# A change to a kernel

A Trainium2 kernel in Tile. Each change is traced through the code before it is run; then its result is given, and at the end why.

## The inputs

From the reference program:

~~~python
D_MODEL = 1024
BATCH = 1
SEQ = 128
DEPTH = 2
DEC_BATCH = 1
DEC_SEQ = 512
PAST_LEN = 128
GRID_W = 64
N_MIXERS = 2
N_CONV_LAYERS = (DEPTH + 1) // 2
N_SSD_LAYERS = DEPTH // 2
CONV_WIDTH = 2 * D_MODEL
CONV_K = 31
SSD_INNER = 2 * D_MODEL
SSD_HEAD_DIM = 64
SSD_HEADS = SSD_INNER // SSD_HEAD_DIM
SSD_GROUPS = 4
D_STATE = 128
SSD_CONV_K = 5
CHUNK = 128
XBC_DIM = SSD_INNER + 2 * SSD_GROUPS * D_STATE
SSD_PROJ_DIM = SSD_INNER + XBC_DIM + 2 * SSD_HEADS
EPS = 1e-6
kernel_name = 'conv_ssd_hybrid_diffusion_step'
_drawn_inputs = setup_inputs
def setup_inputs(seed: int = 0) -> dict:
    key = jax.random.key(seed)
    ks = jax.random.split(key, 32)
    f32 = jnp.float32
    nc, ns = N_CONV_LAYERS, N_SSD_LAYERS
    def nrm(k, shape, s):
        return jax.random.normal(k, shape, f32) * s
    def dt_bias(k):
        dt = jnp.exp(jax.random.uniform(k, (ns, SSD_HEADS), f32, math.log(1e-3), math.log(1e-1)))
        return dt + jnp.log(-jnp.expm1(-dt))
    state_shape = (DEC_BATCH, ns, SSD_HEADS, SSD_HEAD_DIM, D_STATE)
    return {
        'x_prompt': nrm(ks[0], (BATCH, SEQ, D_MODEL), 1.0),
        'x_sample': nrm(ks[1], (DEC_BATCH, DEC_SEQ, D_MODEL), 1.0),
        'state_fwd': nrm(ks[2], state_shape, 0.5),
        'state_bwd': nrm(ks[3], state_shape, 0.5),
        'c': nrm(ks[4], (DEC_BATCH, D_MODEL), 1.0),
        'c_ctx': nrm(ks[5], (D_MODEL,), 1.0),
        'ada_w': nrm(ks[6], (DEPTH, D_MODEL, 3 * D_MODEL), 0.5 * D_MODEL ** -0.5),
        'ada_b': nrm(ks[7], (DEPTH, 3 * D_MODEL), 0.02),
        'norm_g': 1.0 + nrm(ks[8], (DEPTH, D_MODEL), 0.1),
        'conv_w_in': nrm(ks[9], (nc, D_MODEL, 3 * CONV_WIDTH), D_MODEL ** -0.5),
        'conv_b_in': nrm(ks[10], (nc, 3 * CONV_WIDTH), 0.02),
        'conv_w_dw': nrm(ks[11], (nc, CONV_K, CONV_WIDTH), CONV_K ** -0.5),
        'conv_b_dw': nrm(ks[12], (nc, CONV_WIDTH), 0.02),
        'conv_ln_g': 1.0 + nrm(ks[13], (nc, CONV_WIDTH), 0.1),
        'conv_ln_b': nrm(ks[14], (nc, CONV_WIDTH), 0.02),
        'conv_w_out': nrm(ks[15], (nc, CONV_WIDTH, D_MODEL), CONV_WIDTH ** -0.5),
        'ssd_w_in': nrm(ks[16], (ns, D_MODEL, SSD_PROJ_DIM), D_MODEL ** -0.5),
        'ssd_w_conv': nrm(ks[17], (ns, SSD_CONV_K, XBC_DIM), SSD_CONV_K ** -0.5),
        'ssd_b_conv': nrm(ks[18], (ns, XBC_DIM), 0.02),
        'ssd_dt_bias_f': dt_bias(ks[19]),
        'ssd_dt_bias_b': dt_bias(ks[20]),
        'ssd_a_log_f': jnp.log(jax.random.uniform(ks[21], (ns, SSD_HEADS), f32, 1.0, 16.0)),
        'ssd_a_log_b': jnp.log(jax.random.uniform(ks[22], (ns, SSD_HEADS), f32, 1.0, 16.0)),
        'ssd_d': 1.0 + nrm(ks[23], (ns, SSD_HEADS), 0.1),
        'ssd_norm_g': 1.0 + nrm(ks[24], (ns, SSD_INNER), 0.1),
        'ssd_w_out': nrm(ks[25], (ns, SSD_INNER, D_MODEL), SSD_INNER ** -0.5),
        'final_norm_g': 1.0 + nrm(ks[26], (D_MODEL,), 0.1),
    }
def setup_inputs(seed=0):
    import zlib
    import numpy as np
    out = dict(_drawn_inputs(seed))
    spreads = {}
    factors = {'conv_b_in': 8.0, 'conv_b_dw': 6.715, 'conv_ln_b': 8.0, 'ssd_d': 5.682}
    for name, (base, spread) in spreads.items():
        noise = np.random.default_rng([zlib.crc32(name.encode()), seed]).standard_normal(out[name].shape)
        drawn = base * np.exp(spread * noise) if base else spread * noise
        out[name] = jnp.asarray(drawn.astype(out[name].dtype))
    for name, factor in factors.items():
        out[name] = (out[name] * factor).astype(out[name].dtype)
    return out
~~~

## The kernel

This version passes the check below. Parts that the changes do not touch are left out, as marked.

~~~python
from contextlib import ExitStack
import concourse.bass as bass
import concourse.tile as tile
from concourse import mybir
from concourse._compat import with_exitstack
F32 = mybir.dt.float32
F32R = mybir.dt.float32r
I32 = mybir.dt.int32
AF = mybir.ActivationFunctionType
ALU = mybir.AluOpType
P = 128
NT = 640
NP = 128
HN = 320
KD = 8
EPS = 1e-6
CK = 31
NH = 32
NG = 4
PW = 642
_C = {}
# ... lines 22 to 34 left out
def trunk(ctx: ExitStack, tc: tile.TileContext, a: dict):
    nc = tc.nc
    PSUM = bass.MemoryType.PSUM
    gp = ctx.enter_context(tc.tile_pool(name="gp", bufs=1))
    dr = ctx.enter_context(tc.tile_pool(name="dr", bufs=1, space=bass.MemoryType.DRAM))
    V, S, G, T = nc.vector, nc.scalar, nc.gpsimd, nc.tensor
# ... lines 41 to 43 left out
    def c(name, i=0, n=1):
        o = _C[name][0] + i
        if o >= NCST:
            return cst0[0][:, o - NCST : o - NCST + n]
        return cst[:, o : o + n]
    eye = c("eye", 0, 128)
    ones = gp.tile([P, P], F32, name="ones")
    V.memset(ones, 1.0)
    junk = gp.tile([P, 1], F32, name="junk1")
    epsb = gp.tile([P, 1], F32, name="epsb")
# ... lines 54 to 56 left out
        x.append(gp.tile([P, NT], F32, name=f"x{k}"))
    def split_w(src, n, sub, pool=gp, bufs=(2, 3, 3)):
        wf = pool.tile([P, 1024], F32, tag="wf", bufs=bufs[0], name="wf")
        nc.sync.dma_start(out=wf[:, :n], in_=src)
        wh = pool.tile([P, 1024], F32R, tag="wh", bufs=bufs[1], name="wh")
        S.copy(out=wh[:, :n], in_=wf[:, :n])
        wl = pool.tile([P, 1024], F32R, tag="wl", bufs=bufs[2], name="wl")
        sub.tensor_sub(out=wl[:, :n], in0=wf[:, :n], in1=wh[:, :n].bitcast(F32))
        return wh, wl
# ... lines 66 to 69 left out
    S.activation(out=scz[:, :, 0:2], in_=c("cond", 0, 16).rearrange("p (k c) -> p k c", c=2), func=AF.Silu)
    S.activation(out=junk, in_=scz[:, 0, 0:1], func=AF.Sqrt, scale=0.0, bias=epsb)
# ... lines 72 to 77 left out
        ws = []
# ... lines 79 to 83 left out
    def ada_products(ws, ps, busy=None):
# ... lines 85 to 91 left out
        S.copy(out=row, in_=ps[:, 0:256])
# ... lines 93 to 96 left out
    def ada_bias(l, b, ps, act=False):
# ... lines 98 to 102 left out
    def ada_block(l, b, ws, ps, busy=None):
# ... lines 104 to 107 left out
        S.activation(out=gsc[l][:, k, :], in_=mod[l][:, k, 1], func=AF.Identity, scale=c(f"ng{l}", k), bias=c(f"ng{l}", k))
    EVEN = ((0, HN, 0), (HN, NT, 0))
    ODD = ((0, 384, 0), (384, NT, 128))
    def dense(ps, wh, wl, wcol, hi, lo, first, last, banks=EVEN):
        ws, wls = wh[:, wcol : wcol + 128], wl[:, wcol : wcol + 128]
# ... lines 113 to 115 left out
    def dense_all(ps, wh, wl, tiles, wofs, banks=EVEN):
        nk = len(tiles)
        for b, (t0, t1, at) in enumerate(banks):
            for k, (hi, lo) in enumerate(tiles):
                ws, wls = wh[:, wofs[k] : wofs[k] + 128], wl[:, wofs[k] : wofs[k] + 128]
                for n, (w, t) in enumerate(((ws, hi), (ws, lo), (wls, hi))):
                    T.matmul(ps[:, b, at : at + t1 - t0], lhsT=w, rhs=t[:, t0:t1], start=k == 0 and n == 0, stop=k == nk - 1 and n == 2)
    SEGS = ((0, slice(0, 64)), (1, slice(64, HN)))
    def halves(t):
        return t.rearrange("p (b n) -> p b n", b=2)
    def gated_residual(l, m, ps):
        for cd, sl in SEGS:
            xv = halves(x[m])[:, :, sl]
            V.scalar_tensor_tensor(out=xv, in0=ps[:, :, sl], scalar=gain(l, m, cd), in1=xv, op0=ALU.mult, op1=ALU.add)
    FIVE = tuple((ch * 128, 128) for ch in range(5))
    def column_sums(ps, tiles, parts=FIVE):
        for i, (t0, nt) in enumerate(parts):
# ... lines 133 to 135 left out
    def spread(ps, col, parts=FIVE):
        for i, (t0, nt) in enumerate(parts):
            last = T.matmul(ps[:, t0 : t0 + nt], lhsT=col[0:nt, i : i + 1].broadcast_to([nt, P]), rhs=eye[0:nt, 0:nt], start=True, stop=True)
        return ps[:, 0 : parts[-1][0] + parts[-1][1]], last
    QN = 160
# ... lines 141 to 145 left out
        S.activation(out=r, in_=ps, func=AF.Sqrt, scale=1.0 / n, bias=epsb)
        V.reciprocal(out=r, in_=r)
# ... lines 148 to 152 left out
    def hbuf(name, dt=F32R):
        return gp.tile([P, NT], dt, tag="hT", bufs=16, name=name)
    def modulate(l, k, t, o, sub=V, act=False):
        hi, lo = hbuf("h_hi"), hbuf("h_lo")
        for cd, sl in SEGS:
# ... lines 158 to 165 left out
        sub.tensor_sub(out=lo, in0=o, in1=hi.bitcast(F32))
        return hi, lo
    def keep_order(begun):
        prev = {}
        for ins in nc.cur_bb.bb.instructions[begun:]:
            e = str(ins.engine)
            if e in prev:
                tc.add_manual_dep(ins, prev[e], mybir.DependencyInfo(mybir.DependencyClass.NoSync, mybir.DependencyReason.DATA), reason="order")
# ... lines 174 to 178 left out
    def mm(name):
        return pp.tile([P, 2, 512], F32, tag="mm", bufs=2, name=name)
    tm_ctx = ctx.enter_context(ExitStack())
    tmp = tm_ctx.enter_context(tc.tile_pool(name="tm", bufs=1))
    cst0.append(tmp.tile([P, NCST0], F32, name="cst0"))
    px_ctx = ExitStack()
    px = px_ctx.enter_context(tc.tile_pool(name="xps", bufs=1, space=PSUM))
    with tc.tile_pool(name="sp", bufs=1) as sp, tc.tile_pool(name="sps", bufs=1, space=PSUM) as sps:
        def stt(name):
            return sp.tile([P, NT], F32, tag="st", bufs=11, name=name)
# ... lines 189 to 201 left out
        with tc.high_priority(offset=1000):
            for k in range(KD):
                sq = stt("rms_sq")
# ... lines 205 to 209 left out
        S.activation(out=junk, in_=rs0[:, 0:1], func=AF.Sigmoid)
# ... lines 211 to 223 left out
    with tc.tile_pool(name="l0", bufs=1) as lp:
        def cs(name, dt=F32):
            return lp.tile([P, NT], dt, tag="cs", bufs=32, name=name)
# ... lines 227 to 230 left out
        order = [1]
# ... lines 232 to 238 left out
        def in_tile(mt):
            while len(ahead) < 2 and order:
                m = order.pop(0)
                ahead.append((m, split_w(a["w_in1"][m], 1024, G)))
            m, (wh, wl) = ahead.pop(0)
            assert m == mt
            ps = mm(f"u{mt}_")
            dense_all(ps, wh, wl, h, [k * 128 for k in range(KD)])
            return ps
# ... lines 248 to 263 left out
        def rows(t):
            return t.rearrange("p (r w) -> p r w", w=64)
        def conv(items, npool, final=False):
            order = sorted((t for t in range(CK) if t != 15), key=lambda t: -abs(t - 15))
# ... lines 268 to 273 left out
            for tap in taps:
                d = tap - 15
                lo, hi = max(0, -d), min(64, 64 - d)
                for (i, v), acc in zip(items, accs):
                    V.scalar_tensor_tensor(out=rows(acc)[:, :, lo:hi], in0=rows(v)[:, :, lo + d : hi + d], scalar=w_dw(i, tap), in1=rows(acc)[:, :, lo:hi], op0=ALU.mult, op1=ALU.add)
            for (i, v), acc in zip(items, accs):
# ... lines 280 to 285 left out
                ea = e[:, :, :]
# ... lines 287 to 296 left out
                for tap in late:
                    d = tap - 15
                    lo, hi = max(0, -d), min(64, 64 - d)
# ... lines 300 to 310 left out
        def ln_sums(i, ps):
            sq = tmp.tile([P, NT], F32, tag="tm", bufs=2, name="sq")
# ... lines 313 to 320 left out
        def side(i):
            ps = mm("side")
            row = None
            if loaded:
                l, b, ws = loaded.pop(0)
# ... lines 326 to 337 left out
        def gated(i):
# ... lines 339 to 342 left out
            bias = turned(sd, psa)
            item = gate(i, sg, psa)
            bias()
            return item
        def z_tile(j):
            ps = in_tile(32 + j)
            sz[j] = cs(f"sz{j}")
            S.activation(out=halves(sz[j]), in_=ps[:, :, 0:HN], func=AF.Silu, bias=c("b_in", 32 + j))
# ... lines 351 to 383 left out
        for i in range(LAG, 16):
            sq = tmp.tile([P, NT], F32, tag="tm", bufs=2, name="sq")
# ... lines 386 to 393 left out
        def then(ins):
            if todo:
                tc.add_manual_dep(ins.ins, todo[-1].ins.name, mybir.DependencyInfo(mybir.DependencyClass.NoSync, mybir.DependencyReason.DATA), reason="order")
            todo.append(ins)
        with tc.high_priority(offset=1000):
            V.tensor_add(out=ssum, in0=ssum, in1=pst[:, :, 0:QN])
            mq, rq = mr[:, 0], mr[:, 1]
# ... lines 401 to 415 left out
        yh, yl, scaled = [], [], []
# ... lines 417 to 422 left out
        def gate_z(i):
            then(V.tensor_mul(out=sz[i], in0=scaled[i], in1=sz[i]))
            hi = cs("y_hi", F32R) if i < 9 else hbuf("y_hi")
            S.copy(out=hi, in_=sz[i])
            lo = cs("y_lo", F32R)
# ... lines 428 to 439 left out
        S.activation(out=junk, in_=yh[15][:, 0:1].bitcast(F32), func=AF.Sqrt, scale=0.0, bias=epsb)
# ... lines 441 to 444 left out
        sqs = []
        for pi, (m0, nm) in enumerate(((0, 2), (2, 4), (6, 2))):
# ... lines 447 to 449 left out
            for kp in range(8):
                wh, wl = w_next()
# ... lines 452 to 454 left out
            for j in range(nm):
                m = m0 + j
                gated_residual(0, m, pss[j])
                sq = cs("rms_sq")
                S.activation(out=sq, in_=x[m], func=AF.Square)
                if m == 0:
                    acc = sq
                elif m < 6:
                    V.tensor_add(out=acc, in0=acc, in1=sq)
                else:
                    sqs.append(sq)
        wfirst = [split_w(w, 1024, V) for w in (a["w_dt"], a["w_xbc"][0], a["w_xbc"][1])]
        pgs = []
        def gates(n):
            for _ in range(n):
                if not pgs or len(pgs[-1][1]) == 2:
                    pgs.append((mo("ada"), []))
                l, b, ws = loaded.pop(0)
                pgs[-1][1].append((l, b, ada_products(ws, pgs[-1][0][:, len(pgs[-1][1]), :])))
        rps = mm("rps")
        gates(2)
        quarter_sums(rps[:, 0, HN : HN + QN], acc, True, False)
        for n, sq in enumerate(sqs):
            quarter_sums(rps[:, 0, HN : HN + QN], sq, False, n == 1)
        gates(2)
        rs1 = quarter_spread(rps, quarter_rstd(rps[:, 0, HN : HN + QN], 1024, lambda name: lp.tile([P, QN], F32, name=name)))
        for ps, blocks in pgs:
            for n, (l, b, row) in enumerate(blocks):
                ada_turn(row, ps[:, n, 256:260])
                ada_bias(l, b, ps[:, n, 256:260])
        first = [mm("dt"), mm("xs"), mo("xs")]
        h = []
        xr = []
        for k in range(KD):
            xr.append(cs("xr"))
            V.tensor_mul(out=halves(xr[k]), in0=halves(x[k]), in1=rs1)
            h.append(modulate(1, k, xr[k], cs("modo"), V, k % 2 == 1))
            for ps, (wh, wl) in zip(first, wfirst):
                dense(ps, wh, wl, k * 128, *h[k], k == 0, k == 7, ODD)
    tm_ctx.close()
    ap_ctx.close()
    l1_ctx = ctx.enter_context(ExitStack())
    lp = l1_ctx.enter_context(tc.tile_pool(name="l1", bufs=1))
    if True:
        def t2k(name):
# ... lines 500 to 510 stand in the diff
            G.memset(t[:, 0:2], 0.0)
            G.memset(t[:, 130:132], 0.0)
            G.memset(t[:, 644:646], 0.0)
            up.append(t)
        nup = [0]
        def evacuate(ps):
            u = up[nup[0] % 2]
            nup[0] += 1
            S.copy(out=u[:, 2:130], in_=ps[:, 0, 0:NP])
            S.copy(out=halves(u[:, 132:644]), in_=ps[:, :, 128:384])
            return u
        msk = lp.tile([P, P], I32, name="msk")
        nc.sync.dma_start(out=msk, in_=a["msk"])
        colt = [lp.tile([P, 5, P], F32, name=f"cols{n}") for n in (1, 2)]
        cols1, cols2 = ([t[:, ch, :] for ch in range(5)] for t in colt)
        decb = lp.tile([P, P, 3], F32, name="decb")
        acd = dr.tile([P, 384], F32, name="acd")
        decd = dr.tile([P, 3], F32, name="decd")
        def at(back, ch, h):
            return 64 * back + 32 * (ch // 3) + h, ch % 3 * 128
        def tr(name):
            return lp.tile([P, NT], F32, tag="yhl", bufs=8, name=name)[:, 0:384]
        def chunks(t):
            return t.rearrange("p (c l) -> p c l", l=128)
        xr, rp, e, q, t, u, v, one = (tr(n) for n in ("xr", "rp", "e", "q", "t", "u", "v", "one"))
        G.memset(xr, 0.0)
        G.memset(one, 1.0)
        G.memset(chunks(one)[0:64, :, 0:1], 0.0)
        G.memset(chunks(one)[64:128, :, 127:128], 0.0)
        with tc.high_priority(offset=1000):
            an = lp.tile([P, 1], F32, name="an")
            S.activation(out=an, in_=c("alog"), func=AF.Exp)
            pdt = first[0]
            for r in (0, 64):
                S.activation(out=xr[r : r + 32, :], in_=pdt[r : r + 32, 0, 0:384], func=AF.Identity, bias=c("dtb")[r : r + 32, :])
                V.tensor_scalar(out=xr[r + 32 : r + 64, 0:256], in0=pdt[r + 32 : r + 64, 1, 128:384], scalar1=c("dtb")[r + 32 : r + 64, :], scalar2=None, op0=ALU.add)
        ready = {j: evacuate(first[1 + j]) for j in range(2)}
        pa_ctx.close()
        pq = ctx.enter_context(tc.tile_pool(name="l1ps", bufs=1, space=PSUM))
        def time_steps():
            V.scalar_tensor_tensor(out=e, in0=xr, scalar=-1.0, in1=xr, op0=ALU.mult, op1=ALU.min)
            S.activation(out=e, in_=e, func=AF.Exp)
            V.tensor_scalar(out=rp, in0=xr, scalar1=0.0, scalar2=None, op0=ALU.max)
            S.activation(out=v, in_=rp, func=AF.Exp, scale=-1.0)
            V.tensor_scalar(out=q, in0=e, scalar1=2.0, scalar2=None, op0=ALU.add)
            V.reciprocal(out=q, in_=q)
            V.tensor_mul(out=t, in0=e, in1=q)
            V.tensor_mul(out=t, in0=t, in1=t)
            V.tensor_scalar(out=u, in0=t, scalar1=1.0 / 17, scalar2=None, op0=ALU.mult)
            for n in (15, 13, 11, 9, 7, 5, 3):
                V.scalar_tensor_tensor(out=u, in0=u, scalar=1.0 / n, in1=t, op0=ALU.add, op1=ALU.mult)
            V.tensor_scalar(out=u, in0=u, scalar1=1.0, scalar2=2.0, op0=ALU.add, op1=ALU.mult)
            V.tensor_mul(out=q, in0=q, in1=u)
            V.tensor_mul(out=v, in0=v, in1=q)
            V.tensor_add(out=v, in0=v, in1=rp)
            S.activation(out=v, in_=v, func=AF.Ln)
            V.tensor_mul(out=e, in0=e, in1=q)
            V.tensor_add(out=e, in0=e, in1=rp)
            V.tensor_scalar(out=q, in0=e, scalar1=an, scalar2=-1.0, op0=ALU.mult, op1=ALU.mult)
            ac = rp
            V.tensor_tensor_scan(out=ac[0:64, :], data0=one[0:64, :], data1=q[0:64, :], initial=0.0, op0=ALU.mult, op1=ALU.add)
            V.tensor_tensor_scan(out=ac[64:128, ::-1], data0=one[64:128, ::-1], data1=q[64:128, ::-1], initial=0.0, op0=ALU.mult, op1=ALU.add)
            nc.sync.dma_start(out=acd, in_=ac)
            V.tensor_sub(out=chunks(t)[0:64], in0=chunks(ac)[0:64, :, 127:128].broadcast_to([64, 3, 128]), in1=chunks(ac)[0:64])
            V.tensor_sub(out=chunks(t)[64:128], in0=chunks(ac)[64:128, :, 0:1].broadcast_to([64, 3, 128]), in1=chunks(ac)[64:128])
            V.scalar_tensor_tensor(out=v, in0=xr, scalar=0.0, in1=v, op0=ALU.min, op1=ALU.add)
            V.tensor_sub(out=v, in0=ac, in1=v)
            ea = u
            S.activation(out=ea, in_=ac, func=AF.Exp)
            S.activation(out=t, in_=t, func=AF.Exp)
            V.tensor_mul(out=t, in0=t, in1=e)
            de = lp.tile([P, 3], F32, name="de")
            V.tensor_copy(out=de[0:64, :], in_=chunks(ea)[0:64, :, 127])
# ... lines 584 to 657 stand in the diff
                ch = 4 - step if back else 1 + step
                nx = ch - 1 if back else ch + 1
                ps = chunk_state(ch, back)
                st[nx] = lp.tile([P, 512], F32, tag="st", bufs=6, name="stn")
                r, col = at(back, ch, o8)
# ... lines 663 to 814 stand in the diff
            if mp < 3:
                wh, wl = split_w(a["w_out2"][3, mp], 1024, V)
                for k in range(4):
                    w[k, mp] = wh[:, k * 256 : k * 256 + 256], wl[:, k * 256 : k * 256 + 256]
                continue
            wf = gp.tile([P, 1024], F32, tag="wf", bufs=2, name="wf")
            nc.sync.dma_start(out=wf, in_=a["w_out2"][3, mp])
            for kp in range(2):
                wh, wl = hbuf("wh3")[:, 0:512], hbuf("wl3")[:, 0:512]
                S.copy(out=wh, in_=wf[:, kp * 512 : kp * 512 + 512])
                V.tensor_sub(out=wl, in0=wf[:, kp * 512 : kp * 512 + 512], in1=wh.bitcast(F32))
                for k in range(2):
                    w[2 * kp + k, mp] = wh[:, k * 256 : k * 256 + 256], wl[:, k * 256 : k * 256 + 256]
        parts = ((0, 128), (128, 128), (256, 64))
        for b in (1, 0):
            tok = slice(b * HN, b * HN + HN)
            acc = lp.tile([P, HN], F32, tag="xs", bufs=3, name="acc")
            for m in range(KD):
                ps = mm("o2")[:, 0, 0:HN]
                for k in range(4):
                    wh, wl = (z[:, m % 2 * 128 : m % 2 * 128 + 128] for z in w[k, m // 2])
                    for n, (wt, t) in enumerate(((wh, yh[k]), (wh, yl[k]), (wl, yh[k]))):
                        T.matmul(ps, lhsT=wt, rhs=t[:, tok], start=k == 0 and n == 0, stop=k == 3 and n == 2)
                for cd, sl in SEGS:
                    xv = x[m][:, tok][:, sl]
                    V.scalar_tensor_tensor(out=xv, in0=ps[:, sl], scalar=gain(1, m, cd), in1=xv, op0=ALU.mult, op1=ALU.add)
                if m == 0:
                    S.activation(out=acc, in_=x[m][:, tok], func=AF.Square)
                else:
                    sq = lp.tile([P, HN], F32, tag="xs", bufs=3, name="sq")
                    S.activation(out=sq, in_=x[m][:, tok], func=AF.Square)
                    if m < KD - 1:
                        V.tensor_add(out=acc, in0=acc, in1=sq)
            ps = pq.tile([P, 512], F32, tag="b", bufs=3, name="rps")
            column_sums(ps[:, 384:387], [acc, sq], parts)
# ... lines 850 to 853 left out
            rs, _ = spread(ps, rc, parts)
            for k in range(KD):
                o = lp.tile([P, 512], F32, tag="st", bufs=6, name="fo")[:, 0:HN]
                V.scalar_tensor_tensor(out=o, in0=x[k][:, tok], scalar=c("fg", k), in1=rs, op0=ALU.mult, op1=ALU.mult)
                nc.sync.dma_start(out=a["o_y"][:, k, tok], in_=o)
def layout(inp):
# ... lines 860 to 883 left out
    def put(name, arr):
        lo, hi = _C[name]
        cs[: arr.shape[0], lo:hi] = arr
    def cols(v):
# ... lines 888 to 913 left out
def unlayout(o_y, o_st):
    import numpy as np
    y = np.ascontiguousarray(o_y.transpose(2, 1, 0)).reshape(2, HN, 1024)
    st = np.ascontiguousarray(o_st.reshape(2, NG, P, 8, 64).transpose(0, 1, 3, 4, 2)).reshape(2, 1, 1, NH, 64, 128)
# ... lines 918 to 937 left out
~~~

## The check

Each version is built for the chip and then run in the instruction-level simulator with its race detector on. The run must end, and the outputs must be finite and agree with the reference within bounds. A version can fail by a data race, a semaphore race, a deadlock, NaN or inf, wrong values, a read of memory that it has not written, or a refusal by the build. The simulator fills memory that was never written with NaN and refuses most reads of bytes that still belong to an earlier tile. Tile gives a tile its slot at its first write; tiles of one tag take their slots in the order in which the code first writes them, while other ready work may be reordered; a deadlock over slots is found when the kernel is built.

## Change 1, to the kernel above

~~~diff
--- before.py
+++ after.py
@@ -500,11 +500,6 @@
             return lp.tile([P, 656], F32, tag="xs", bufs=3, name=name)
         def tnt(name):
             return t2k(name)[:, 0:NT]
-        def in_tile(name, src):
-            ps = mm(name)
-            wh, wl = split_w(src, 1024, V)
-            dense_all(ps, wh, wl, h, [k * 128 for k in range(KD)], ODD)
-            return ps
         up = []
         for i in range(2):
             t = lp.tile([P, 646], F32, name=f"up{i}")
@@ -584,74 +579,186 @@
             V.tensor_copy(out=de[64:128, :], in_=chunks(ea)[64:128, :, 0])
             nc.sync.dma_start(out=decd, in_=de)
             nc.sync.dma_start(out=decb, in_=decd.unsqueeze(0).broadcast_to([P, P, 3]))
-            for n, z in enumerate((v, ea, t, e)):
-                pt = pq.tile([P, 512], F32, tag="b", bufs=3, name="pt")
-                for ch in range(3):
-                    T.transpose(pt[:, ch * 128 : ch * 128 + 128], z[:, ch * 128 : ch * 128 + 128], eye)
-                pv = pt[:, 0:384].rearrange("p (c d b h) -> p c d b h", c=3, d=2, b=2)
-                cv_ = colt[n // 2][:, :, 64 * (n % 2) : 64 * (n % 2) + 64].rearrange("p c (d h) -> p c d h", d=2)
-                S.copy(out=cv_[:, 0:3], in_=pv[:, :, :, 0, :])
-                V.tensor_copy(out=cv_[:, 3:5], in_=pv[:, 0:2, :, 1, :])
+            return v, ea, t, e
+        def turn_columns(n, z):
+            pt = pq.tile([P, 512], F32, tag="b", bufs=3, name="pt")
+            for ch in range(3):
+                T.transpose(pt[:, ch * 128 : ch * 128 + 128], z[:, ch * 128 : ch * 128 + 128], eye)
+            pv = pt[:, 0:384].rearrange("p (c d b h) -> p c d b h", c=3, d=2, b=2)
+            cv_ = colt[n // 2][:, :, 64 * (n % 2) : 64 * (n % 2) + 64].rearrange("p c (d h) -> p c d h", d=2)
+            S.copy(out=cv_[:, 0:3], in_=pv[:, :, :, 0, :])
+            V.tensor_copy(out=cv_[:, 3:5], in_=pv[:, 0:2, :, 1, :])
+        clock = [0.0]
+        done = set()
+        pending = []
+        def later(wait, what, key=None):
+            pending.append((clock[0] + wait, what, key))
+        def emit_pending(i):
+            due, what, key = pending.pop(i)
+            with tc.high_priority(offset=AHEAD):
+                what()
+            if key:
+                done.add(key)
+        class Stream:
+            def __init__(self, gen):
+                self.gen, self.alive = gen, True
+                self.step()
+            def step(self):
+                try:
+                    with tc.high_priority(offset=AHEAD):
+                        wait, self.needs = next(self.gen)
+                    self.due = clock[0] + wait
+                except StopIteration:
+                    self.alive = False
+            def free(self):
+                return all(n in done for n in self.needs)
+        def drive(filler, streams):
+            needs = next(filler, None)
+            while True:
+                streams[:] = [z for z in streams if z.alive]
+                hit = [z for z in streams if z.free() and z.due <= clock[0]]
+                if hit:
+                    hit[0].step()
+                    continue
+                hit = [i for i, p in enumerate(pending) if p[0] <= clock[0]]
+                if hit:
+                    emit_pending(hit[0])
+                    continue
+                if needs is not None and all(n in done for n in needs):
+                    needs = next(filler, None)
+                    continue
+                due = [z.due for z in streams if z.free()] + [p[0] for p in pending]
+                if not due:
+                    assert needs is None and not streams, (needs, [z.needs for z in streams])
+                    return
+                clock[0] = max(clock[0], min(due))
+        wsrc, wready = [], []
+        def w_fill(n):
+            while len(wready) < n and wsrc:
+                ap_, sub = wsrc.pop(0)
+                wready.append(split_w(ap_, 1024, sub))
+        def weights():
+            w_fill(1)
+            w = wready.pop(0)
+            w_fill(1)
+            return w
+        def dense_steps(ps, wh, wl, tiles, wofs, banks):
+            nk = len(tiles)
+            for b, (t0, t1, at_) in enumerate(banks):
+                for k, (hi, lo) in enumerate(tiles):
+                    ws, wls = wh[:, wofs[k] : wofs[k] + 128], wl[:, wofs[k] : wofs[k] + 128]
+                    for n, (w, t_) in enumerate(((ws, hi), (ws, lo), (wls, hi))):
+                        T.matmul(ps[:, b, at_ : at_ + t1 - t0], lhsT=w, rhs=t_[:, t0:t1], start=k == 0 and n == 0, stop=k == nk - 1 and n == 2)
+                        clock[0] += (t1 - t0) / 2400 + 0.0135
+                    if k % 2:
+                        yield ()
         def xbc(name, j, tag, bufs):
-            u = ready.pop(j) if j in ready else evacuate(in_tile(name, a["w_xbc"][j]))
+            if j in ready:
+                u = ready.pop(j)
+            else:
+                ps = mm(name)
+                wh, wl = weights()
+                yield from dense_steps(ps, wh, wl, h, [k * 128 for k in range(KD)], ODD)
+                u = evacuate(ps)
             acc = lp.tile([P, PW], F32, tag=tag, bufs=bufs, name=name)
             S.activation(out=acc, in_=u[:, 0:PW], func=AF.Identity, scale=c("w_c", j * 5), bias=c("b_c", j))
             for d in range(1, 5):
                 V.scalar_tensor_tensor(out=acc, in0=u[:, d : d + PW], scalar=c("w_c", j * 5 + d), in1=acc, op0=ALU.mult, op1=ALU.add)
-            silu[name] = S.activation(out=acc, in_=acc, func=AF.Silu)
+            S.activation(out=acc, in_=acc, func=AF.Silu)
             return acc
-        silu = {}
         def cofs(ch):
             return 0 if ch == 0 else 2 + ch * 128
         D8 = lambda ap: ap.rearrange("p (h q) -> p h q", h=8)
         def bc64(cols, o):
             return cols[:, o : o + 8].unsqueeze(2).broadcast_to([P, 8, 64])
-        grp = {}
-        def to_tokens(src, dst):
-            for c0, c1 in ((1, 5), (0, 1)):
+        grp = [{} for _ in range(NG)]
+        TURN = 11.0
+        def to_tokens(src, dst, key):
+            def part(c0, c1):
                 pt = pq.tile([P, 512], F32, tag="tr", bufs=1, name="ptx")
                 for ch in range(c0, c1):
                     T.transpose(pt[:, (ch - c0) * 128 : (ch - c0) * 128 + 128], src[:, cofs(ch) : cofs(ch) + 128], eye)
+                    clock[0] += 0.109
                 S.copy(out=dst[:, c0:c1, :], in_=pt[:, 0 : (c1 - c0) * 128].rearrange("p (c n) -> p c n", n=128))
-        def phase_x(g):
-            xt = lp.tile([P, 5, 512], F32, tag="xt", bufs=2, name="xt")
-            grp[g] = dict(xt=[xt[:, ch, :] for ch in range(5)])
-            for j in range(4):
-                xs = xbc("xs", 4 * g + j, "xs", 3)
-                to_tokens(xs, xt[:, :, j * 128 : j * 128 + 128])
-                yield
-        def phase_bc(g):
-            B = xbc("B", 16 + g, "bc", 2)
-            Bt = lp.tile([P, 5, 128], F32, tag="Bt", bufs=1, name="Bt")
-            to_tokens(B, Bt)
-            yield
-            C = xbc("C", 20 + g, "bc", 2)
-            grp[g].update(B=B, Bt=Bt, C=C, silu=silu["C"])
-            yield
-        last_spread, last_root = {}, {}
-        def phase_z(g):
-            zt = grp[g]["zt"] = lp.tile([P, 4, NT], F32, tag="zs", bufs=1, name="zs")
-            for j in range(4):
-                with ExitStack() as hold:
-                    if g and j == 2:
-                        hold.enter_context(tc.issue_after(last_spread[g - 1].ins))
-                    ps = in_tile("pz", a["w_z"][4 * g + j])
-                zh = halves(zt[:, j])
-                S.activation(out=zh[:, :, 64:HN], in_=ps[:, :, 128:384], func=AF.Silu)
-                S.activation(out=zh[:, :, 0:64], in_=ps[:, 0, 0:NP].rearrange("p (b n) -> p b n", b=2), func=AF.Silu)
-                yield
-        def phase_b(g):
-            xt, B, Bt, C = (grp[g][n] for n in ("xt", "B", "Bt", "C"))
+            later(TURN, lambda: part(1, 5))
+            later(TURN + 2.0, lambda: part(0, 1), key)
+        def x_tile(g, j):
+            if j == 0:
+                if g > 1:
+                    yield (("gated", g - 2),)
+                xt = lp.tile([P, 5, 512], F32, tag="xt", bufs=2, name="xt")
+                grp[g].update(xt=xt)
+            xt = grp[g]["xt"]
+            xs = yield from xbc("xs", 4 * g + j, "xs", 3)
+            to_tokens(xs, xt[:, :, j * 128 : j * 128 + 128], ("x", g, j))
+        def b_tile(g):
+            if g:
+                yield (("scan", g - 1),)
+            B = grp[g]["B"] = yield from xbc("B", 16 + g, "bc", 2)
+            Bt = grp[g]["Bt"] = lp.tile([P, 5, 128], F32, tag="Bt", bufs=1, name="Bt")
+            to_tokens(B, Bt, ("B", g))
+        def c_tile(g):
+            if g:
+                yield (("scan", g - 1),)
+            grp[g]["C"] = yield from xbc("C", 20 + g, "bc", 2)
+            done.add(("C", g))
+        def z_tile(g, j):
+            if j == 0:
+                if g:
+                    yield (("normed", g - 1),)
+                grp[g]["zt"] = lp.tile([P, 4, NT], F32, tag="zs", bufs=1, name="zs")
+            ps = mm("pz")
+            wh, wl = weights()
+            yield from dense_steps(ps, wh, wl, h, [k * 128 for k in range(KD)], ODD)
+            zh = halves(grp[g]["zt"][:, j])
+            S.activation(out=zh[:, :, 64:HN], in_=ps[:, :, 128:384], func=AF.Silu)
+            S.activation(out=zh[:, :, 0:64], in_=ps[:, 0, 0:NP].rearrange("p (b n) -> p b n", b=2), func=AF.Silu)
+            done.add(("z", g, j))
+        def out2(g, mp):
+            yield (("norm", g),)
+            yh, yl = grp[g]["yh"], grp[g]["yl"]
+            wh, wl = weights()
+            for j in range(2):
+                ps = mm("o2")
+                yield from dense_steps(ps, wh, wl, list(zip(yh, yl)), [k * 256 + j * 128 for k in range(4)], EVEN)
+                gated_residual(1, 2 * mp + j, ps)
+            done.add(("out2", g, mp))
+        def decays(g, ch):
             o8 = 8 * g
+            gfs = []
+            for hq in range(2):
+                gf = lp.tile([P, 512], F32, tag="gf", bufs=4, name="gf").rearrange("p (h n) -> p h n", h=4)
+                gb = lp.tile([P, 512], F32, tag="gb", bufs=2, name="gb").rearrange("p (h n) -> p h n", h=4)
+                for back, gt in enumerate((gf, gb)):
+                    o = 32 * back + o8 + 4 * hq
+                    r, col = at(back, ch, o8 + 4 * hq)
+                    nc.scalar.dma_start(out=gt, in_=acd[r : r + 4, col : col + 128].unsqueeze(0).broadcast_to([P, 4, 128]))
+                    G.tensor_sub(out=gt, in0=gt, in1=cols1[ch][:, o : o + 4].unsqueeze(2).broadcast_to([P, 4, 128]))
+                V.copy_predicated(out=gf, mask=msk.unsqueeze(1).broadcast_to([P, 4, 128]), data=gb)
+                gfs.append(gf)
+            for gf in gfs:
+                S.activation(out=gf, in_=gf, func=AF.Exp)
+            return gfs
+        ORDER = (4, 3, 2, 1, 0)
+        ORDER3 = (4, 3, 0, 2, 1)
+        def scan(g, T_):
+            yield 0.0, [("B", g), ("x", g, 3)] + [("cols",)] * (g == 0)
+            B, Bt = grp[g]["B"], grp[g]["Bt"]
+            xt = [grp[g]["xt"][:, ch, :] for ch in range(5)]
+            o8 = 8 * g
+            order = ORDER if g < 3 else ORDER3
             sf, sb = {}, {}
             for st, key, c0 in ((sf, "st_f", 1), (sb, "st_b", 4)):
                 st[c0] = lp.tile([P, 512], F32, tag="st", bufs=6, name=f"{key}{c0}")
-                nc.sync.dma_start(out=st[c0], in_=a[key][g])
+                nc.scalar.dma_start(out=st[c0], in_=a[key][g])
+            if g == 0:
+                grp[g]["gfs"] = decays(g, order[0])
             def chunk_state(ch, back):
                 xw = lp.tile([P, 512], F32, tag="xw", bufs=2, name="xw")
                 G.tensor_mul(out=D8(xw), in0=D8(xt[ch]), in1=bc64(cols2[ch], 32 * back + o8))
                 ps = pq.tile([P, 512], F32, tag="b", bufs=3, name="pst")
                 T.matmul(ps, lhsT=Bt[:, ch, :], rhs=xw, start=True, stop=True)
+                clock[0] += 0.86
                 return ps
             def chain(step, back):
                 st = sb if back else sf
@@ -663,152 +770,179 @@
                 dec = decb[:, r : r + 8, col // 128].unsqueeze(2).broadcast_to([P, 8, 64])
                 G.tensor_mul(out=D8(st[nx]), in0=D8(st[ch]), in1=dec)
                 V.tensor_add(out=st[nx], in0=st[nx], in1=ps)
-            def spare(name):
-                return pq.tile([P, 512], F32, tag="b", bufs=3, name=name) if g < 3 else pq.tile([P, 512], F32, tag="tr", bufs=1, name=name)
             def final_prompt(back):
                 ps = chunk_state(0, back)
                 o = lp.tile([P, 512], F32, tag="st", bufs=6, name="stp")
                 S.copy(out=o, in_=ps)
                 nc.sync.dma_start(out=a["o_st"][back, g], in_=o)
-            def decays(ch):
-                gfs = []
-                for hq in range(2):
-                    gf = lp.tile([P, 512], F32, tag="gf", bufs=5, name="gf").rearrange("p (h n) -> p h n", h=4)
-                    gb = lp.tile([P, 512], F32, tag="gf", bufs=5, name="gb").rearrange("p (h n) -> p h n", h=4)
-                    for back, gt in enumerate((gf, gb)):
-                        o = 32 * back + o8 + 4 * hq
-                        r, col = at(back, ch, o8 + 4 * hq)
-                        nc.sync.dma_start(out=gt, in_=acd[r : r + 4, col : col + 128].unsqueeze(0).broadcast_to([P, 4, 128]))
-                        G.tensor_sub(out=gt, in0=gt, in1=cols1[ch][:, o : o + 4].unsqueeze(2).broadcast_to([P, 4, 128]))
-                    V.copy_predicated(out=gf, mask=msk.unsqueeze(1).broadcast_to([P, 4, 128]), data=gb)
-                    with ExitStack() as hold:
-                        if True:
-                            hold.enter_context(tc.issue_after(grp[g]["silu"].ins))
-                            if g:
-                                hold.enter_context(tc.issue_after(last_root[g - 1].ins))
-                        S.activation(out=gf, in_=gf, func=AF.Exp)
-                    gfs.append(gf)
-                return gfs
-            def chunk_y(ch, gfs):
+            for s_ in range(3):
+                yield 3.0 * (s_ > 0), ()
+                chain(s_, 0)
+            yield 3.0, [("C", g)]
+            C = grp[g]["C"]
+            y = None
+            def turn_y(ch, y):
+                pt = pq.tile([P, 512], F32, tag="b", bufs=3, name="pty")
+                for j in range(4):
+                    T.transpose(pt[:, j * 128 : j * 128 + 128], y[:, j * 128 : j * 128 + 128], eye)
+                    clock[0] += 0.109
+                V.tensor_add(out=xt[ch], in0=xt[ch], in1=pt)
+                done.add(("y", g, ch))
+            for n, ch in enumerate(order):
                 l0 = cofs(ch)
+                gfs = grp[g]["gfs"]
+                if n < 3:
+                    chain(n, 1)
+                if n < 4:
+                    grp[g]["gfs"] = decays(g, order[n + 1])
+                elif g < 3:
+                    grp[g + 1]["gfs"] = decays(g + 1, (ORDER if g < 2 else ORDER3)[0])
+                if n:
+                    yield 0.1 * T_, ()
+                    turn_y(order[n - 1], y)
+                yield 0.1 * T_, ()
                 pcb = pq.tile([P, 512], F32, tag="b", bufs=3, name="pcb")
                 T.matmul(pcb[:, 0:128], lhsT=B[:, l0 : l0 + 128], rhs=C[:, l0 : l0 + 128], start=True, stop=True)
+                clock[0] += 0.22
                 cbd = lp.tile([P, 1], F32, tag="cbd", bufs=2, name="cbd")
                 V.scalar_tensor_tensor(out=pcb[:, 128:256], in0=pcb[:, 0:128], scalar=1.0, in1=eye, op0=ALU.mult, op1=ALU.mult, accum_out=cbd)
                 co = lp.tile([P, 8], F32, tag="co", bufs=2, name="co")
                 V.scalar_tensor_tensor(out=co, in0=cols2[ch][:, 96 + o8 : 104 + o8], scalar=cbd, in1=c("d", o8, 8), op0=ALU.mult, op1=ALU.add)
-                y = lp.tile([P, 512], F32, tag="y", bufs=2, name="y")
+                y = lp.tile([P, 512], F32, tag="y", bufs=1, name="y")
                 G.tensor_mul(out=D8(y), in0=D8(xt[ch]), in1=co.unsqueeze(2).broadcast_to([P, 8, 64]))
                 for gf in gfs:
                     V.tensor_mul(out=gf, in0=gf, in1=pcb[:, 0:128].unsqueeze(1).broadcast_to([P, 4, 128]))
                 if ch:
-                    for st, o in ((sf, 64 + o8), (sb, 96 + o8)):
+                    for m, (st, o) in enumerate(((sf, 64 + o8), (sb, 96 + o8))):
+                        if m:
+                            yield 0.15 * T_, ()
                         po = pq.tile([P, 512], F32, tag="b", bufs=3, name="po")
                         T.matmul(po, lhsT=C[:, l0 : l0 + 128], rhs=st[ch], start=True, stop=True)
+                        clock[0] += 0.86
                         yo = lp.tile([P, 512], F32, tag="yo", bufs=2, name="yo")
                         V.tensor_mul(out=D8(yo), in0=D8(po), in1=bc64(cols1[ch], o))
                         G.tensor_add(out=y, in0=y, in1=yo)
+                if n < 2:
+                    yield 0.1 * T_, ()
+                    final_prompt(n)
+                yield 0.15 * T_, ()
                 py = pq.tile([P, 512], F32, tag="b", bufs=3, name="py")
                 for hh in range(8):
                     r, col = hh % 2 * 64, hh // 2 * 128
                     T.matmul(py[r : r + 64, col : col + 128], lhsT=xt[ch][:, hh * 64 : hh * 64 + 64], rhs=gfs[hh // 4][:, hh % 4, :], start=True, stop=True)
-                yt = lp.tile([P, 512], F32, tag="yo", bufs=2, name="yt")
-                S.copy(out=yt, in_=py)
-                pt = spare("pty")
+                clock[0] += 1.1
+                S.copy(out=xt[ch], in_=py)
+                yield (0.35 if n < 4 else 0.0) * T_, ()
+            done.add(("scan", g))
+            yield 5.0, ()
+            turn_y(order[4], y)
+        def norm(g, sides):
+            chs = {(0, 1): (0, 1, 2, 3, 4), (1,): (0, 3, 4), (0,): (0, 1, 2)}[sides]
+            yield 0.0, [("y", g, ch) for ch in chs] + ([("out2", g - 1, mp) for mp in range(4)] if g else [])
+            xt = grp[g]["xt"]
+            if "yh" not in grp[g]:
+                grp[g].update(yh=[], yl=[])
+            yh, yl = grp[g]["yh"], grp[g]["yl"]
+            zt = None
+            for j in range(4):
+                yield 0.0, [("z", g, j)]
+                zt = grp[g]["zt"]
+                for b in sides:
+                    for z, yv in (
+                        (zt[:, j, b * HN : b * HN + 64], xt[:, 0, j * 128 + 64 * b : j * 128 + 64 * b + 64]),
+                        (zt[:, j, b * HN + 64 : b * HN + HN].rearrange("p (c n) -> p c n", c=2), xt[:, 1 + 2 * b : 3 + 2 * b, j * 128 : j * 128 + 128]),
+                    ):
+                        V.tensor_mul(out=z, in0=z, in1=yv)
+            done.add(("gated", g))
+            rows, tok = slice(64 * sides[0], 64 * sides[-1] + 64), slice(HN * sides[0], HN * sides[-1] + HN)
+            ps = {}
+            for j in range(4):
+                sqs = []
+                for b in sides:
+                    sqs.append(lp.tile([P, 512], F32, tag=("xw", "yo")[b], bufs=2, name="ysq"))
+                    S.activation(out=sqs[-1][:, 0:HN], in_=zt[:, j, b * HN : b * HN + HN], func=AF.Square)
+                yield 2.0, ()
+                if j == 0:
+                    ps[sides[0]] = pq.tile([P, 512], F32, tag="tr", bufs=1, name="rms")
+                    sums = ps[sides[0]][:, HN : HN + QN]
+                for b, sq in zip(sides, sqs):
+                    for q_ in (0, 1):
+                        r = 64 * b + 32 * q_
+                        T.matmul(sums[r : r + 32, :], lhsT=ones[:, 0:32], rhs=sq[:, q_ * QN : q_ * QN + QN], start=j == 0, stop=j == 3)
+                clock[0] += 0.3
+            rq = lp.tile([P, QN], F32, tag="rq", bufs=1, name="rq")[rows]
+            S.activation(out=rq, in_=sums[rows], func=AF.Sqrt, scale=1.0 / 512, bias=epsb[rows])
+            V.reciprocal(out=rq, in_=rq)
+            for b in sides:
+                yield 4.0, ()
+                if b not in ps:
+                    ps[b] = pq.tile([P, 512], F32, tag="tr", bufs=1, name="rms")
+                for q_ in (2 * b, 2 * b + 1):
+                    T.matmul(ps[b][:, q_ % 2 * QN : q_ % 2 * QN + QN], lhsT=eye[rows, 32 * q_ : 32 * q_ + 1].broadcast_to([rows.stop - rows.start, P]), rhs=rq, start=True, stop=True)
+                clock[0] += 0.6
+                sl = slice(b * HN, b * HN + HN)
                 for j in range(4):
-                    T.transpose(pt[:, j * 128 : j * 128 + 128], y[:, j * 128 : j * 128 + 128], eye)
-                V.tensor_add(out=yt, in0=yt, in1=pt)
-                zt = grp[g]["zt"]
-                if ch:
-                    t0 = (0, 64, 192, 384, 512)[ch]
-                    zv, yv = zt[:, :, t0 : t0 + 128], yt.rearrange("p (j n) -> p j n", j=4)
-                else:
-                    zv, yv = zt.rearrange("p j (b n) -> p j b n", b=2)[:, :, :, 0:64], yt.rearrange("p (j b n) -> p j b n", j=4, b=2)
-                V.tensor_mul(out=zv, in0=zv, in1=yv)
-            for s in range(3):
-                chain(s, 0)
-                yield
-            for back in range(2):
-                final_prompt(back)
-            yield
-            zt = grp[g]["zt"]
-            yh, yl = [], []
-            grp[g].update(yh=yh, yl=yl)
+                    if len(yh) < 4:
+                        for lst in (yh, yl):
+                            lst.append(lp.tile([P, NT], F32R, tag="yhl", bufs=8, name="yhl") if g < 3 else hbuf("yhl"))
+                    t_ = zt[:, j]
+                    V.scalar_tensor_tensor(out=t_[:, sl], in0=t_[:, sl], scalar=c("sn_g", 4 * g + j), in1=ps[b][:, 0:HN], op0=ALU.mult, op1=ALU.mult)
+                    S.copy(out=yh[j][:, sl], in_=t_[:, sl])
+                    V.tensor_sub(out=yl[j][:, sl], in0=t_[:, sl], in1=yh[j][:, sl].bitcast(F32))
+            done.add(("normed", g))
+            yield 3.0, ()
+            done.add(("norm", g))
+        AHEAD = 300
+        fill = []
+        def item(gen, src=None, sub=V):
+            if src is not None:
+                wsrc.append((src, sub))
+            fill.append(gen)
+        for j in range(4):
+            item(x_tile(0, j), a["w_xbc"][j] if j > 1 else None, G)
+        item(b_tile(0), a["w_xbc"][16], G)
+        item(c_tile(0), a["w_xbc"][20], G)
+        for j in range(4):
+            item(x_tile(1, j), a["w_xbc"][4 + j], G)
+        for g in range(NG):
+            if 0 < g < 3:
+                for j in range(4):
+                    item(x_tile(g + 1, j), a["w_xbc"][4 * (g + 1) + j])
+            if 0 < g < 3:
+                for mp in range(4):
+                    item(out2(g - 1, mp), a["w_out2"][g - 1, mp], G)
             for j in range(4):
-                for lst in (yh, yl):
-                    lst.append(lp.tile([P, NT], F32R, tag="yhl", bufs=8, name="yhl") if g < 3 else hbuf("yhl"))
-            def normalised(sides):
-                ps = {b: spare("rms") for b in sides}
-                sums = ps[sides[0]][:, HN : HN + QN]
-                rows, tok = slice(64 * sides[0], 64 * sides[-1] + 64), slice(HN * sides[0], HN * sides[-1] + HN)
-                for j in range(4):
-                    sqs = []
-                    for b in sides:
-                        sqs.append(lp.tile([P, 512], F32, tag=("xw", "yo")[b], bufs=2, name="ysq"))
-                        S.activation(out=sqs[-1][:, 0:HN], in_=zt[:, j, b * HN : b * HN + HN], func=AF.Square)
-                    for b, sq in zip(sides, sqs):
-                        for q in (0, 1):
-                            r = 64 * b + 32 * q
-                            T.matmul(sums[r : r + 32, :], lhsT=ones[:, 0:32], rhs=sq[:, q * QN : q * QN + QN], start=j == 0, stop=j == 3)
-                r = lp.tile([P, QN], F32, tag="rq", bufs=1, name="rq")[rows]
-                last_root[g] = S.activation(out=r, in_=sums[rows], func=AF.Sqrt, scale=1.0 / 512, bias=epsb[rows])
-                V.reciprocal(out=r, in_=r)
-                for b in sides:
-                    for q in (2 * b, 2 * b + 1):
-                        last_spread[g] = T.matmul(ps[b][:, q % 2 * QN : q % 2 * QN + QN], lhsT=eye[rows, 32 * q : 32 * q + 1].broadcast_to([rows.stop - rows.start, P]), rhs=r, start=True, stop=True)
-                for j in range(4):
-                    t = zt[:, j]
-                    for b in sides:
-                        sl = slice(b * HN, b * HN + HN)
-                        V.scalar_tensor_tensor(out=t[:, sl], in0=t[:, sl], scalar=c("sn_g", 4 * g + j), in1=ps[b][:, 0:HN], op0=ALU.mult, op1=ALU.mult)
-                    S.copy(out=yh[j][:, tok], in_=t[:, tok])
-                    V.tensor_sub(out=yl[j][:, tok], in0=t[:, tok], in1=yh[j][:, tok].bitcast(F32))
-                    yield
-            order = (4, 3, 2, 1, 0) if g < 3 else (4, 3, 0, 2, 1)
-            gfs = decays(order[0])
-            for n, ch in enumerate(order):
-                if n < 3:
-                    chain(n, 1)
-                ready = gfs
-                if PRE and n < 4:
-                    gfs = decays(order[n + 1])
-                chunk_y(ch, ready)
-                if not PRE and n < 4:
-                    gfs = decays(order[n + 1])
-                yield
-                if g == 3 and n == 2:
-                    yield from normalised((1,))
-            yield from normalised((0, 1) if g < 3 else (0,))
-        def out2(g):
-            yh, yl = grp[g]["yh"], grp[g]["yl"]
-            for mp in range(4):
-                wh, wl = split_w(a["w_out2"][g, mp], 1024, G)
-                for j in range(2):
-                    ps = mm("o2")
-                    dense_all(ps, wh, wl, list(zip(yh, yl)), [k * 256 + j * 128 for k in range(4)])
-                    gated_residual(1, 2 * mp + j, ps)
-                yield
-        AHEAD = 1000
-        PRE = True
-        def rest(*gens):
-            for g in gens:
-                for _ in g:
-                    pass
-        x0 = phase_x(0)
+                item(z_tile(g, j), a["w_z"][4 * g + j])
+            if g < 3:
+                item(b_tile(g + 1), a["w_xbc"][17 + g])
+                item(c_tile(g + 1), a["w_xbc"][21 + g])
+            else:
+                for mp in range(4):
+                    item(out2(g - 1, mp), a["w_out2"][g - 1, mp], G)
+        def filler():
+            for f in fill:
+                yield from f
+                yield ()
+        begun = len(nc.cur_bb.bb.instructions)
         with tc.high_priority(offset=AHEAD):
-            next(x0)
-            next(x0)
-        time_steps()
-        rest(x0)
-        for g in range(NG):
-            rest(phase_bc(g))
-            rest(phase_z(g))
-            if g:
-                rest(out2(g - 1))
-            with tc.high_priority(offset=AHEAD):
-                rest(phase_b(g))
-            if g < 3:
-                rest(phase_x(g + 1))
+            for n, z in enumerate(time_steps()):
+                later(42.0 + n, lambda n=n, z=z: turn_columns(n, z), ("cols",) if n == 3 else None)
+        def scans():
+            for g, T_ in enumerate((13.0, 21.0, 21.0, 16.0)):
+                yield from scan(g, T_)
+        def norms():
+            for g in range(3):
+                yield from norm(g, (0, 1))
+            yield from norm(3, (1,))
+            yield from norm(3, (0,))
+        drive(filler(), [Stream(scans()), Stream(norms())])
+        prev = None
+        for ins in nc.cur_bb.bb.instructions[begun:]:
+            if ins.engine == mybir.EngineType.PE:
+                if prev is not None:
+                    tc.add_manual_dep(ins, prev, mybir.DependencyInfo(mybir.DependencyClass.NoSync, mybir.DependencyReason.DATA), reason="order")
+                prev = ins.name
+        yh, yl = grp[3]["yh"], grp[3]["yl"]
         yh, yl = grp[3]["yh"], grp[3]["yl"]
         w = {}
         for mp in range(4):
~~~

### Trace

1. Hunks in order.
 - Hunk 1 removes the layer-1 `in_tile`.
 - Hunk 2a splits the transposes of `time_steps` into `turn_columns` (PSUM tag `b`).
 - Hunk 2b adds a model clock, `later`, `Stream`, `drive`, `weights` and `dense_steps`.
 - Hunk 2c rewrites `xbc`, `x_tile`, `b_tile`, `c_tile`, `z_tile` and `out2` as generators, and also rewrites `to_tokens` (PSUM tag `tr`, bufs=1, now deferred) and `decays` (`gf` 4, `gb` 2).
 - Hunk 3 rewrites `scan` (`y` bufs=1, result copied into `xt[ch]`) and `norm` (tag `tr` tile `rms`). It also adds the `fill` list and chains all PE instructions with NoSync edges in code order.

2. Names. `in_tile`, `silu`, `last_spread`, `last_root`, `spare` and `PRE` lose their definitions. No printed line after the change reads them. `AHEAD` is bound before `drive` runs. SBUF: `gf` goes from 5 slots to 4+2 (+2 KiB), `y` from 2 to 1 (-2 KiB), so the net growth is nil.

3. Overwriting `xt[ch]`. Does `S.copy(out=xt[ch], in_=py)` destroy tokens that a later state product needs? Forward chains read chunks 1, 2, 3 before the loop. The backward `chain(n, 1)` reads chunk 4-n. `ORDER` overwrites chunk 4-n only at the end of trip n. In `ORDER3`, chunk 0 is overwritten at n=2 while `chain(2, 1)` reads chunk 2, still intact. `final_prompt` reads chunk 0 at n=0 and n=1, before either order reaches it. Closed by `if n < 2`.

4. Tag `st`, bufs=6. First writes: f1, b4, f2, f3, f4, then b3 at n=0 make six. `po` of chunk 4 is the last reader of f4 and b4, so the first `stp` and b2 find slots. Chunk 3 frees f3 and b3 before the second `stp` and b1. Every freeing reader precedes the need in code order.

5. Tag `b`, bufs=3. `pst`, `pcb`, `po`, `py`, `pty` and `pt` each finish their reads before a yield. None stays open across another stream's work.

6. Tag `tr`, bufs=1. Two users exist: `ptx` in `part`, opened and read in one call, and `rms`. The latter is opened at `if j == 0: ps[sides[0]] = pq.tile(... tag="tr", bufs=1 ...)`. It is written again for j=1, 2, 3, each after `yield 2.0, ()`, read by the Sqrt, and after `yield 4.0, ()` written by the spread matmul, because `if b not in ps` is false for the first side. It therefore stays live across four yields. The question is whether `drive` emits a pending `part` in that window. Nothing in `done` or `needs` forbids it, so only the clock decides.

7. Clock units. A dense tile in `ODD` yields every two k: 6*(384/2400+0.0135)=1.041 four times, then 6*(256/2400+0.0135)=0.721 four times, 7.05 in all. Start: x(0,0) and x(0,1) cost no dense time. Tiles x(0,2), x(0,3), B0, C0, x(1,0) and x(1,1) end near 45 with their transposes included. `cols` becomes due at 45 (`42.0 + n`, n=3), so scan 0 starts near 45.

8. Scan 0. Three chains with three waits of 3 put the loop start near 57 or later. With T_=13, least durations are:
 - n=0: 0.85*13 + 4.76 = 15.8
 - n=1: 17.5
 - n=2: 15.4
 - n=3: 14.5
 - n=4: 6.3

 The scan ends no earlier than about 127. The filler has x(1,2), x(1,3) and four z tiles after 45: 42.3, plus about 12 of scan matmuls and 2 of turns, so near 102. It then meets `b_tile(1)`, whose `yield (("scan", g - 1),)` blocks it. The margin is about 25, so rounding in the polling does not change this.

9. Let t be the end of scan 0. `done.add(("scan", g))` is followed by `yield 5.0, ()`, and the filler starts B1 at t. Its steps fall at t+1.04, 2.08, 3.12, 4.16, 4.89, 5.61. `turn_y` for chunk 0 runs at 5.61 and adds 0.436, giving 6.04. The norm stream is now free: all z entries are done, it multiplies, adds `("gated", 0)`, issues the first squares and waits to 8.04. B1's last two steps end at 7.49. `to_tokens` then sets due times t+18.49 and t+20.49 (`TURN = 11.0`).

10. C1 begins: 8.53. Norm j=0 opens `rms`, giving 8.83, next due 10.83. C1 at 10.91: j=1, due 13.21. C1 at 13.69: j=2, due about 15.99. x(2,0), permitted by `gated` 0, at 16.47: j=3, clock 16.77; Sqrt, reciprocal, then `yield 4.0`, due 20.77. Even without polling losses the spread cannot come before 6.04+4*2.0+4*0.3+4.0=19.24, which is after 18.49.

11. x(2,0) steps reach 17.81 and 18.85. There `p[0] <= clock[0]` holds for B1's first part and `emit_pending` runs `part(1, 5)`. Its `T.transpose(pt...)` is the first write of `ptx`, in the only `tr` slot. The previous owner `rms` still has accessors ahead in the code: the spread matmuls and the `V.scalar_tensor_tensor` reads of `ps[b][:, 0:HN]`.

12. Can the spread be moved ahead? The final loop adds `tc.add_manual_dep(ins, prev, ...)` for every `mybir.EngineType.PE` instruction from `begun`, so the spread comes after the `ptx` transposes. `ptx` waits for the release of `rms`; that release waits for the spread; the spread waits for `ptx`. That is a cycle. High priority reorders ready work only, and neither side is ready. The slot is not stolen, so this is no stale read, and the bank is not shared, so it is no race.

13. Remaining places. `bc` bufs=2: B1 and C1 wait for scan 0. `xt` bufs=2: x(2,0) waits for `gated` 0. `zs` bufs=1: z(1,0) waits for `normed` 0. `yhl` reuse in groups 1 and 2 follows the `("out2", g - 1, mp)` needs. These are guarded by conditions, unlike `tr`. Lines 141 to 145 and 663 onwards are partly unseen, but they do not hold the `tr` allocations.

14. Weighing. The `tr` cycle follows from fixed constants in emission order, so it is the same on every build and is found before any value is computed. Forecast: the scheduler stops over the `tr` slot in group 0's norm. The remaining doubt is the hand simulation of the clock, whose narrowest margin is under one unit (18.49 against the ideal 19.24, and against 20.77 as traced).

Verdict before the run: it deadlocks (chance of passing: 7 in 100).

### Result

The version deadlocked.

~~~text
DeadlockException: Deadlock detected!
Tile gf_7885 (needed by I-7887, InstDMACopy from kernel.py::735) is waiting for a slot of tag 'gf' (without tag= or offset=, a tile's tag is its name) of pool 'l1' (bufs=4); all of that tag's slots are held by gf_7194, gf_7201, gf_7643, gf_7650.
Tile gb_8147 (needed by I-8150, InstDMACopy from kernel.py::735) is waiting for a slot of tag 'gb' (without tag= or offset=, a tile's tag is its name) of pool 'l1' (bufs=2); all of that tag's slots are held by gb_7886, gb_7893.
Tile xw_7583 (needed by I-7584, InstTensorTensor from kernel.py::758) is waiting for a slot of tag 'xw' (without tag= or offset=, a tile's tag is its name) of pool 'l1' (bufs=2); all of that tag's slots are held by xw_7496, xw_7543.
Tile wh_7626 (needed by I-7627, InstTensorCopy from kernel.py::62) is waiting for a slot of tag 'wh' (without tag= or offset=, a tile's tag is its name) of pool 'gp' (bufs=3); all of that tag's slots are held by wh_7330, wh_7420, wh_7533.
Tile wf_7829 (needed by I-7830, InstDMACopy from kernel.py::60) is waiting for a slot of tag 'wf' (without tag= or offset=, a tile's tag is its name) of pool 'gp' (bufs=2); all of that tag's slots are held by wf_7624, wf_7740.
Tile ptx_7449 (needed by I-7450, InstMatmult from kernel.py::680) is waiting for a slot of tag 'tr' of pool 'l1ps' (bufs=1); all of that tag's slots are held by rms_7340.
If the tiles on a line above must be live at the same time, raise bufs= for their tag or give some of them another tag.
  line 1068, in kernel: with tile.TileContext(nc, schedule_with_timeline_sim=True) as tc:
~~~

## Trying a fix

Steps 11 and 12 found this fault: `ptx_7449`, needed by I-7450 at line 680, is the transpose tile that waits for the only `tr` slot, held by `rms_7340`. The `gf`, `gb`, `xw`, `wh` and `wf` lines are work stopped behind that cycle.

~~~diff
--- before.py
+++ after.py
@@ -864,5 +864,5 @@
                 yield 2.0, ()
                 if j == 0:
-                    ps[sides[0]] = pq.tile([P, 512], F32, tag="tr", bufs=1, name="rms")
+                    ps[sides[0]] = pq.tile([P, 512], F32, tag="b", bufs=3, name="rms")
                     sums = ps[sides[0]][:, HN : HN + QN]
                 for b, sq in zip(sides, sqs):
~~~

The long-lived `rms` now takes one of three `b` slots. Every other `b` tile is written and read within one step, so two slots keep turning over. The second side's `rms` stays in `tr` and finishes without a yield, as does each `ptx`. Shape and bank count stay the same, and so does the clock order. Counts for `gf`, `st`, `xw`, `xs` and `yhl` hold in code order; the remaining risk is a value or race fault hidden by the deadlock. Chance of passing: 86 in 100.

The patched version passed the check.

The run confirms that moving the first side's `rms` to tag `b` clears the deadlock, and no second fault shows; the patched version was not run on a chip. The patch removes the cycle itself. It gives up one of the three `b` slots while that tile is open. It puts the first side's tile back in the tag that `spare("rms")` gave it for g < 3 before the change, and leaves the interleaving and the fixed PE order as the change made them. The second side's `rms` may stay in `tr`, since no yield falls between its first write and its last read.

## Why change 1 failed

The rule comes from the code and the message: with PE order fixed in code order, a tile that holds the only free slot of its tag must not stay open where the first PE write of a later tile of that tag is ordered ahead of a PE instruction that the open tile's release waits for. Here that instruction is the spread matmul. A read on another engine that comes later in code order does not by itself close a cycle, unless it waits for such a PE instruction. Before the change the PE order was not fixed in code order, and two further things protected these lines. `spare("rms")` took a slot of tag `b` for g < 3, and `rest` drained each phase whole, so no token transposes came between the first write of `rms` and its last read.

On a chip. The build stops while the instructions are being ordered, so no program exists and nothing reaches a chip.

The trace in hindsight. Steps 6 and 9 to 12 decided it, and their clock sums recount.

Step 2 is false in part: `in_tile` is listed among names that "lose their definitions", but layer 0 still defines its own `in_tile`, and the layer-0 `z_tile` reads it with `ps = in_tile(32 + j)`. Only the layer-1 definition goes.

The result settles the open doubt of step 14: `rms` does hold the slot when `ptx` asks. The message does not name the group; the hand simulation makes group 0 and B1 likely. The pass of the patched version, which moves only that tile, bears out that the other waits were downstream.

To carry over. When a change interleaves generators and then fixes the PE order, check each PSUM tile that lives across a yield, those of a `bufs=1` tag first. Find whether other emitters of that tag can use up its slots before the tile's last matmul, or before any other PE instruction that its last reads wait for, since a model clock is no guard.
